# A change to a kernel

A Trainium2 kernel in raw Bass. Each change is traced through the code before it is run; then its result is given, and at the end why.

## The inputs

From the reference program:

~~~python
D_MODEL = 2048
BATCH = 1
SEQ = 256
DEPTH = 1
CHUNK = 64
EPS = 1e-6
POOL_WIDTH = 1024
POOL_WINDOWS = (2, 4, 8, 16)
N_POOL_GROUPS = 4
POOL_GROUP = POOL_WIDTH // N_POOL_GROUPS
N_Q_HEADS = 16
N_KV_HEADS = 4
HEAD_DIM = 64
ATTN_WIDTH = N_Q_HEADS * HEAD_DIM
KV_WIDTH = N_KV_HEADS * HEAD_DIM
WINDOW = 128
WINDOW_CHUNKS = WINDOW // CHUNK
CONV_WIDTH = 1024
CONV_KERNEL = 31
N_BRANCHES = 3
IN_SPLITS = (POOL_WIDTH, POOL_WIDTH, ATTN_WIDTH, KV_WIDTH, KV_WIDTH, ATTN_WIDTH,
             CONV_WIDTH, CONV_WIDTH, CONV_WIDTH, N_BRANCHES * D_MODEL)
IN_WIDTH = 2 * POOL_WIDTH + 2 * ATTN_WIDTH + 2 * KV_WIDTH + 3 * CONV_WIDTH + N_BRANCHES * D_MODEL
kernel_name = "hybrid_pool_swa_conformer_parallel"
_drawn_inputs = setup_inputs
def setup_inputs(seed: int = 0) -> dict:
    key = jax.random.key(seed)
    ks = jax.random.split(key, 20)
    f32 = jnp.float32
    def nrm(k, shape, scale):
        return jax.random.normal(k, shape, f32) * scale
    L, D = DEPTH, D_MODEL
    return {
        "x": nrm(ks[0], (BATCH, SEQ, D), 1.0),
        "c": nrm(ks[1], (BATCH, D), 1.0),
        "norm_g": 1.0 + nrm(ks[2], (L, D), 0.05),
        "w_ada": nrm(ks[3], (L, D, 3 * D), 0.5 * D ** -0.5),
        "b_ada": nrm(ks[4], (L, 3 * D), 0.01),
        "w_in": nrm(ks[5], (L, D, IN_WIDTH), D ** -0.5),
        "pool_w": nrm(ks[6], (L, N_POOL_GROUPS, POOL_GROUP, POOL_GROUP), POOL_GROUP ** -0.5),
        "pool_scale": 1.0 + nrm(ks[7], (L, POOL_WIDTH), 0.1),
        "attn_sink": nrm(ks[8], (L, N_Q_HEADS), 1.0),
        "conv_dw": nrm(ks[9], (L, CONV_KERNEL, CONV_WIDTH), CONV_KERNEL ** -0.5),
        "conv_dw_b": nrm(ks[10], (L, CONV_WIDTH), 0.01),
        "conv_ln_g": 1.0 + nrm(ks[11], (L, CONV_WIDTH), 0.05),
        "conv_ln_b": nrm(ks[12], (L, CONV_WIDTH), 0.01),
        "conv_pw": nrm(ks[13], (L, CONV_WIDTH, CONV_WIDTH), CONV_WIDTH ** -0.5),
        "w_branch_pool": nrm(ks[14], (L, POOL_WIDTH, D), POOL_WIDTH ** -0.5),
        "w_branch_attn": nrm(ks[15], (L, ATTN_WIDTH, D), ATTN_WIDTH ** -0.5),
        "w_branch_conv": nrm(ks[16], (L, CONV_WIDTH, D), CONV_WIDTH ** -0.5),
        "w_out": nrm(ks[17], (L, D, D), D ** -0.5),
        "final_g": 1.0 + nrm(ks[18], (D,), 0.05),
    }
def setup_inputs(seed=0):
    import zlib
    import numpy as np
    out = dict(_drawn_inputs(seed))
    spreads = {}
    factors = {'norm_g': 6.072,
     'b_ada': 8.0,
     'pool_scale': 5.814,
     'attn_sink': 8.0,
     'conv_dw_b': 64.0,
     'conv_ln_g': 49.522,
     'conv_ln_b': 200.0}
    for name, (base, spread) in spreads.items():
        noise = np.random.default_rng([zlib.crc32(name.encode()), seed]).standard_normal(out[name].shape)
        drawn = base * np.exp(spread * noise) if base else spread * noise
        out[name] = __import__('jax').numpy.asarray(drawn.astype(out[name].dtype))
    for name, factor in factors.items():
        out[name] = (out[name] * factor).astype(out[name].dtype)
    return out
~~~

## The kernel

This version passes the check below. Parts that the changes do not touch are left out, as marked.

~~~python
import concourse.bass as bass
from concourse import mybir
from contextlib import ExitStack
P = 128
D_MODEL, SEQ = 2048, 256
TH = SEQ // P
KT = D_MODEL // P
COLS = 512
PK = 4
RING = 4
EPS = 1e-6
BRANCH = 1024
BT = BRANCH // P
TAPS = 31
HEADS, KV_HEADS, HEAD_DIM = 16, 4, 64
GROUP = HEADS // KV_HEADS
CHUNK = 64
WINDOWS = (2, 4, 8, 16)
PAD = 16
SLOT = TAPS - 1 + SEQ
COL_POOL_U, COL_POOL_Z, COL_Q, COL_KV, COL_ATTN_Z = 0, 1024, 2048, 3072, 3584
COL_CONV_A, COL_CONV_B, COL_CONV_Z, COL_GATES = 4608, 5632, 6656, 7680
MASKED = -1e30
V_NORM_G, V_B_ADA, V_POOL_SCALE, V_DW_B, V_LN_G, V_LN_B, V_ROWS = 0, 16, 48, 56, 64, 72, 80
CHUNKS = [("a0", 4), ("b0", 4), ("a1", 4), ("b1", 4), ("u0", 4), ("u1", 4), ("zp0", 4), ("zp1", 4),
# ... lines 26 to 30 left out
OPEN = ("a0", "b0", "a1", "b1", "u0", "u1", "zp0")
QUARTERS = 4
WIDTH = len(OPEN)
OPENING = WIDTH * QUARTERS
STAY = 2
TURNING = ("o0", "o1")
START = sum(_pieces for _, _pieces in CHUNKS) - 4 * PK
NUM, CHUNK_OF, END = {}, {}, {}
# ... lines 39 to 46 left out
    _m += _pieces
    if _name != "a1":
        NUM[_name] = _n
        _n += 1
M_END = _m
DOTS, TILES = 5, 3
ROWS = TILES * P
LOADS = [("dot", 0, _i) for _i in range(DOTS)] + [("rows", 0, _i) for _i in range(4)]
DOTS_AT = [{2: (0,), 3: (1,), 4: (2, 3), 5: (4,)}] + [{2: (0,), 3: (1, 2), 4: (3,), 5: (4,)}] * 2
for _k in range(QUARTERS):
    for _j in range(WIDTH):
        LOADS += [("weights", WIDTH * _k + _j, 0)]
        if _k + 1 < QUARTERS:
            _row = _j - (1 if _k else 2)
            LOADS += [("rows", _k + 1, _row)] * (0 <= _row < 4) + [("dot", _k + 1, _i) for _i in DOTS_AT[_k].get(_j, ())]
GATE_AFTER = tuple(107 + 7 * _q + _i for _q in range(4) for _i in (0, 1, 3, 4))
for _m in range(OPENING, M_END):
    LOADS += [("weights", _m, 0)]
    if _m in GATE_AFTER:
        LOADS += [("gate", *divmod(GATE_AFTER.index(_m), 4))]
LOAD_OF = {load: g for g, load in enumerate(LOADS)}
RAWS = 6
SLOT_OF, BEFORE = [], []
_last = {_s: -1 for _s in range(RAWS)}
for _g in range(len(LOADS)):
    _s = _g % RAWS if _g <= LOAD_OF["weights", WIDTH * (QUARTERS - 1), 0] else min(range(RING), key=_last.get)
    SLOT_OF.append(_s)
    BEFORE.append(_last[_s])
    _last[_s] = _g
def load_of(m):
    return LOAD_OF["weights", m, 0]
def landed(g):
    return sum(16 for s, load in zip(SLOT_OF[:g + 1], LOADS) if s == SLOT_OF[g])
def shifts(g):
    return sum(load[0] == "rows" for load in LOADS[:g + 1])
def raws(g):
    return g + 1 - shifts(g)
HALVED = (1, WIDTH - 2, WIDTH - 1, WIDTH)
TAPS_AT = {m: 4 for m in range(27, 89)}
QUAD = 32
TURNS = ("glu0", "u0", "u1", "glu1", "z0", "q0", "q1", "z1", "m0", "m1", "m2", "m3")
def program(nc, a, out):
    F32 = mybir.dt.float32
    F32R = mybir.dt.float32r
    ALU = mybir.AluOpType
    ACT = mybir.ActivationFunctionType
    AX = mybir.AxisListType.X
    SHARE = 1280
    base = 16512
    KB = 1024
    def at(name, shape, dt, offset):
        return nc.alloc_sbuf_tensor_at(name, shape, dt, offset=base + offset)
    act_h = at("act_h", [P, KT, SEQ], F32R, 0)
    act_l = at("act_l", [P, KT, SEQ], F32R, 16 * KB)
    wh = at("wh", [P, RING, PK, COLS], F32R, 32 * KB)
    wl = at("wl", [P, RING, PK, COLS], F32R, 64 * KB)
    raw = [at(f"raw{s}", [P, PK, COLS], F32, offset * KB) for s, offset in enumerate((96, 104, 112, 120, 128, 184))]
    raw_rows = [at(f"raw_rows{s}", [P, PK, ROWS], F32, offset * KB) for s, offset in enumerate((96, 104, 112, 120, 128, 184))]
    square_out = at("square_out", [P, D_MODEL], F32, 144 * KB)
    h_tmp = at("h_tmp", [P, PK, SEQ], F32, 136 * KB)
    x_chan = at("x_chan", [P, KT, SEQ], F32, 144 * KB)
    x_tok = [at("x_tok0", [P, D_MODEL], F32, 160 * KB), at("x_tok1", [P, D_MODEL], F32, 192 * KB)]
    c_row = at("c_row", [P, D_MODEL], F32, 168 * KB)
    c_diagonal = at("c_diagonal", [P, KT, P], F32, 136 * KB)
    shift_rows = at("shift_rows", [P, COLS], F32, 178 * KB)
    c_wide = at("c_wide", [P, KT, QUAD], F32, 180 * KB)
    part = {name: at(f"part_{name}", [P, TH, COLS], F32, offset * KB)
            for name, offset in (("a1", 192), ("b1", 196), ("u0", 160), ("u1", 164), ("zp0", 140))}
    conv_slots = at("conv_slots", [P, BT + 2, SLOT], F32, 128 * KB)
    conv_low = at("conv_low", [P, BT + 2, SLOT], F32R, 128 * KB)
    conv_acc = conv_slots[:, 0:BT, 0:SEQ]
    ln_rstd = at("ln_rstd", [P, SEQ], F32, 140 * KB)
    ln_newton = at("ln_newton", [P, SEQ], F32, 141 * KB)
    squares = at("squares", [P, BT, SEQ], F32, 176 * KB)
    c_h = at("c_h", [P, BT, SEQ], F32R, 176 * KB)
    c_l = conv_low[:, 0:BT, 0:SEQ]
    glu_a = [at("glu_a0", [P, TH, COLS], F32, 184 * KB), part["a1"]]
    glu_b = at("glu_b", [P, TH, COLS], F32, 188 * KB)
    pool_in = at("pool_in", [P, BT, PAD + SEQ], F32, 144 * KB)
    win_a = at("win_a", [P, 2, PAD + SEQ], F32, 144 * KB + 8704)
    win_b = at("win_b", [P, 2, PAD + SEQ], F32, 144 * KB + 10880)
    pool_silu = [part["zp0"], at("pool_silu1", [P, TH, COLS], F32, 188 * KB)]
    pool_w = at("pool_w", [P, 4, 2, SEQ], F32, 168 * KB)
    zs_pool = at("zs_pool", [P, TH, BRANCH], F32, 176 * KB)
    k_chan = at("k_chan", [P, KV_HEADS // 2, SEQ], F32, 140 * KB)
    q_chan = at("q_chan", [P, 2, GROUP, SEQ], F32, 144 * KB)
    probs = at("probs", [P, GROUP * SEQ], F32, 152 * KB)
# ... lines 134 to 137 left out
    kv_tok = at("kv_tok", [P, TH, COLS], F32, 196 * KB)
    blocks = {name: at(f"blocks_{name}", [P, 4, 4, TH, QUAD], F32, offset * KB)
              for name, offset in (("glu0", 176), ("u0", 180), ("u1", 184), ("glu1", 196), ("z0", 184), ("q0", 184), ("q1", 184), ("z1", 188),
                                   ("m0", 176), ("m1", 180), ("m2", 176), ("m3", 180))}
    scratch = {name: nc.dram_tensor(f"turned_{name}", (QUAD, 4, 4 * TH, 4, QUAD), F32, kind="Internal").ap()
# ... lines 143 to 152 left out
    ident = at("ident", [P, P], F32, 200 * KB)
    ones = at("ones", [P, P], F32, 200 * KB + 512)
    vec = at("vec", [P, V_ROWS], F32, 201 * KB)
    taps = at("taps", [P, TAPS * BT], F32, 201 * KB + 384)
    mask = at("mask", [P, P + SEQ], F32, 201 * KB + 1408)
    gate_sums = at("gate_sums", [P, COLS], F32, 201 * KB + 2944)
    gate_high = at("gate_high", [P, COLS], F32R, 201 * KB + 384)
# ... lines 160 to 185 left out
    with ctx:
        def bank(name, shape):
            return ctx.enter_context(nc.psum_tensor(name, shape, F32))
        def sem(name):
            return ctx.enter_context(nc.semaphore(name))
        acc = [bank("acc_even", [P, TH, COLS]), bank("acc_odd", [P, TH, COLS])]
        pa = bank("side_a", [P, 2 * COLS])
        pb = bank("side_b", [P, 2 * COLS])
        pa_tok = pa[:, :].rearrange("p (h c) -> p h c", h=TH)
        pb_tok = pb[:, :].rearrange("p (h c) -> p h c", h=TH)
        x_loaded = [sem("x_low_loaded"), sem("x_high_loaded")]
        vec_loaded, tap_loaded = sem("vec_loaded"), sem("tap_loaded")
        c_loaded, sink_loaded, pool_w_loaded = sem("c_loaded"), sem("sink_loaded"), sem("pool_w_loaded")
        gate_b_loaded, x_res_loaded, final_loaded = sem("gate_b_loaded"), sem("x_res_loaded"), sem("final_loaded")
        stored = sem("stored")
        loaded = [sem(f"loaded_{s}") for s in range(RAWS)]
        high_done = sem("high_done")
        raw_done = sem("raw_done")
        shift_done = sem("shift_done")
        used = sem("used")
        acc_free = [sem("acc_even_free"), sem("acc_odd_free")]
        pool_chain, dve_chain = sem("pool_chain"), sem("dve_chain")
        ident_ready, consts_ready, pads_ready = sem("ident_ready"), sem("consts_ready"), sem("pads_ready")
        counts_ready = sem("counts_ready")
        c_ready = sem("c_ready")
        c_spread, c_diagonal_ready = sem("c_spread"), sem("c_diagonal_ready")
        c_row_mm, c_row_ready = sem("c_row_multiplied"), sem("c_row_ready")
        half_high, half_low, first_products = sem("half_high"), sem("half_low"), sem("first_products_ready")
        first_loaded, first_high, first_low = sem("first_half_loaded"), sem("first_half_high"), sem("first_half_low")
        part_copied, part_added, part_done = sem("part_copied"), sem("part_added"), sem("part_done")
        part_silu = sem("part_silu")
        var_ready, root_ready = sem("var_ready"), sem("root_ready")
        x_squared, x_scaled = sem("x_squared"), sem("x_scaled")
        x_t, x_copied = sem("x_transposed"), sem("x_copied")
        shift_copied = sem("shift_copied")
        mod_t, mod_ready = sem("mod_transposed"), sem("mod_ready")
        h_full, h_high, h_ready = sem("h_full"), sem("h_high"), sem("h_ready")
        glu_ready = sem("glu_ready")
        conv_dve, ln_partial = sem("conv_dve"), sem("ln_partial")
        ln_summed, ln_centered, ln_squared = sem("ln_summed"), sem("ln_centered"), sem("ln_squared")
        ln_sq_summed, ln_scaled, ln_silu = sem("ln_sq_summed"), sem("ln_scaled"), sem("ln_silu")
        ln_high, ln_ready = sem("ln_high"), sem("ln_ready")
        pw_gated = sem("pw_gated")
        mixed_ready = sem("mixed_ready")
        pool_mm, pool_z_used = sem("pool_mm"), sem("pool_z_used")
# ... lines 231 to 249 left out
        SOURCE = {"a0": (w_in, COL_CONV_A), "a1": (w_in, COL_CONV_A + COLS), "b0": (w_in, COL_CONV_B),
# ... lines 251 to 263 left out
        def freed(name):
            return acc_free[NUM[name] % 2], NUM[name] // 2 + 1
        def sums_of(name):
            return acc[NUM[name] % 2] if name in NUM else pa_tok
        PARTS = WIDTH - STAY
        part_banks = [pa[:, 0:COLS], pa[:, COLS:2 * COLS], pb[:, COLS:2 * COLS]]
        def part_turn(m, h):
            return 2 * (PARTS * (m // WIDTH) + m % WIDTH - STAY) + h
        def x_side(b):
            return acc[b % 2][:, :, :].rearrange("p h (t s) -> p (h t) s", s=SEQ)
        UNITS = 2 * KV_HEADS
        PAIRS = GROUP // 2
        def unit_pair(u):
            return u // 4
        def unit_heads(u):
            for n in range(GROUP):
                j = n // PAIRS
                yield n, j, 2 * unit_pair(u) + j, PAIRS * (u // 2 % 2) + n % PAIRS
        def score_step(u):
            return 71 + 2 * u
        def gate_bank(q):
            return (pb, pa)[q // 2][:, bass.ts(q % 2, COLS)]
        def merged_tiles(j):
            return merged[:, :, bass.ts(j, COLS)].rearrange("p q (t s) -> p q t s", t=2)
        def halves_of(act, j):
            return act[:, 4 * j:4 * j + 4, :].rearrange("p (q t) s -> p q t s", q=2)
        @block.sync
        def _(sp):
            sp.dma_start(c_in, a["c"][0].rearrange("(p k) -> p k", k=KT)).then_inc(c_loaded, 16)
            for g, (kind, q, i) in enumerate(LOADS):
                if g == 1:
                    for h in range(TH):
# ... lines 296 to 307 left out
                else:
                    if kind == "dot":
                        dst, tiles = raw[SLOT_OF[g]][:, :, :].rearrange("p t c -> p (t c)"), a["ada_dots"][q, i]
                    else:
                        dst, tiles = raw_rows[SLOT_OF[g]][:, :, :], a["ada_rows"][q, i]
                    sp.dma_start(dst, tiles).then_inc(loaded[SLOT_OF[g]], 16)
                    continue
                first = 0
                if g in (load_of(0), load_of(WIDTH - 1)):
                    first = PK // 2
                    sp.dma_start(raw[SLOT_OF[g]][:, 0:first, :], tiles[:, 0:first, :]).then_inc(first_loaded, 16)
                sp.dma_start(raw[SLOT_OF[g]][:, first:PK, :], tiles[:, first:PK, :]).then_inc(loaded[SLOT_OF[g]], 16)
            for h in range(TH):
                for n in range(2):
                    cols = slice(SHARE // 2 * n, SHARE // 2 * (n + 1))
                    sp.wait_ge(out_ready, 2 * h + n + 1)
                    sp.dma_start(out_rows[:, h, cols], x_res[:, h, cols]).then_inc(stored, 16)
            sp.wait_ge(stored, 16 * 3 * TH)
        @block.gpsimd
        def _(pool):
            count = [0]
            def chained(ins):
                count[0] += 1
                ins.then_inc(pool_chain, 1)
                pool.wait_ge(pool_chain, count[0])
            chained(nc.gpsimd.memset(ident[:, :], 0.0))
            nc.gpsimd.affine_select(out=ident[:, :], in_=ident[:, :], compare_op=ALU.not_equal, fill=1.0,
                                    base=0, pattern=[[-1, P]], channel_multiplier=1).then_inc(ident_ready, 1)
            pool.dma_start(vec[:, :], a["vectors"]).then_inc(vec_loaded, 16)
            pool.dma_start(taps[:, :], a["conv_dw"]).then_inc(tap_loaded, 16)
            nc.gpsimd.iota(inv_count[:, 3, :], pattern=[[1, PAD]], base=1, channel_multiplier=0,
                           allow_small_or_imprecise_dtypes=True).then_inc(counts_ready, 1)
            nc.gpsimd.memset(ones[:, :], 1.0)
            chained(nc.gpsimd.memset(mask[:, :], 0.0))
            nc.gpsimd.memset(mask[0:CHUNK, CHUNK:P], MASKED)
            nc.gpsimd.memset(mask[0:CHUNK, P + 3 * CHUNK:P + 4 * CHUNK], MASKED)
            nc.gpsimd.memset(mask[CHUNK:P, P:P + CHUNK], MASKED).then_inc(consts_ready, 1)
            pool.wait_ge(h_ready, KT)
            pool.dma_start(sinks, a["attn_sink"][0, :].partition_broadcast(P)).then_inc(sink_loaded, 16)
            pool.dma_start(pool_w[:, :, :, :], a["pool_w"]
                           ).then_inc(pool_w_loaded, 16)
            nc.gpsimd.memset(conv_slots[:, 2:BT + 2, 0:TAPS - 1], 0.0)
            nc.gpsimd.memset(pool_in[:, :, 0:PAD], 0.0).then_inc(pads_ready, 1)
            def store_blocks(name):
                pool.wait_ge(blocks_ready, TURNS.index(name) + 1)
                for a_ in range(4):
                    pool.dma_start(scratch[name].rearrange("j b n a i -> j (b n) a i")[:, :, a_, :],
                                   blocks[name][QUAD * a_:QUAD * (a_ + 1), :, :, :, :].rearrange("j b t h i -> j (b t h) i")
                                   ).then_inc(blocks_stored, 16)
                pool.wait_ge(blocks_stored, 16 * 4 * (TURNS.index(name) + 1))
            def load_turned(name, dst):
                pool.dma_start(dst.rearrange("p t s -> p (t s)"), scratch[name].rearrange("j b n a i -> b j (n a i)")
                               ).then_inc(turned[name], 16)
            def load_rows(name, dst):
                for t in range(4):
                    pool.dma_start(dst[:, t, :], scratch[name].rearrange("j b (t h) a i -> t b j (h a i)", t=4)[t]
                                   ).then_inc(turned[name], 16)
            store_blocks("glu0")
            load_rows("glu0", conv_slots[:, 2:6, TAPS - 1:SLOT])
# ... lines 367 to 372 left out
            store_blocks("z0")
            pool.wait_ge(y_t, 2)
            load_turned("z0", zs_attn[:, 0:4, :])
            store_blocks("q0")
            pool.wait_ge(used, END["bp3"])
            load_turned("q0", q_chan[:, 0, :, :])
            store_blocks("q1")
            load_turned("q1", q_chan[:, 1, :, :])
            store_blocks("z1")
            load_turned("z1", zs_attn[:, 4:8, :])
            pool.wait_ge(used, END["pw1"])
            pool.dma_start(x_res[:, :, :], x_rows).then_inc(x_res_loaded, 16)
            pool.wait_ge(y_t, 4)
            pool.dma_start(gate_rows[:, :], a["b_ada"][0, 2 * D_MODEL:3 * D_MODEL].partition_broadcast(P)
                           ).then_inc(gate_b_loaded, 16)
            for j in range(4):
                store_blocks(f"m{j}")
                rows = scratch[f"m{j}"].rearrange("j b (q n) a i -> q b j (n a i)", q=2)
                for q in range(2):
                    pool.dma_start(merged[:, q, bass.ts(j, COLS)], rows[q]).then_inc(turned[f"m{j}"], 16)
            pool.dma_start(final_rows[:, :], a["final_g"].partition_broadcast(P)).then_inc(final_loaded, 16)
        @block.scalar
        def _(act):
            def split(m):
                if m < M_END:
# ... lines 398 to 407 left out
                    if m in HALVED:
                        nc.scalar.activation(wh[:, m % RING, low, :], raw[SLOT_OF[g]][:, low, :], ACT.Copy
                                             ).then_inc(half_high, 1)
                        act.wait_ge(loaded[SLOT_OF[g]], landed(g))
                        nc.scalar.activation(wh[:, m % RING, rest, :], raw[SLOT_OF[g]][:, rest, :], ACT.Copy
                                             ).then_inc(high_done, 1)
                        return
                    nc.scalar.activation(wh[:, m % RING], raw[SLOT_OF[g]][:, :, :], ACT.Copy).then_inc(high_done, 1)
            def evacuate(name, dst, func):
                act.wait_ge(used, END[name])
                nc.scalar.activation(dst, sums_of(name)[:, :, :], func).then_inc(acc_free[NUM[name] % 2], 1)
            def spread(dst, src, ready, count, signal):
                act.wait_ge(ready, count)
                nc.scalar.activation(dst, src, ACT.Copy).then_inc(signal, 1)
            def by_tiles(bank_):
                return bank_[:, :].rearrange("p (t s) -> p t s", t=4)
# ... lines 424 to 435 left out
            def copy_shift(q):
                spread(shift_rows[:, 0:ROWS], pb[:, 0:ROWS], shift_done, 4 * (q + 1), shift_copied)
            def first_split_tile(t):
                act.wait_ge(first_loaded, 16)
                nc.scalar.activation(wh[:, 0, t, :], raw[SLOT_OF[load_of(0)]][:, t, :], ACT.Copy).then_inc(first_high, 1)
            def first_split_rest():
                g = load_of(0)
                tiles = slice(PK // 2, PK)
                act.wait_ge(loaded[SLOT_OF[g]], landed(g))
                nc.scalar.activation(wh[:, 0, tiles, :], raw[SLOT_OF[g]][:, tiles, :], ACT.Copy).then_inc(high_done, 1)
            def modulate_tile(t):
                act.wait_ge(first_products, 1)
                act.wait_ge(mod_ready, 1)
                nc.scalar.activation(act_h[:, t, :], h_tmp[:, t, :], ACT.Identity, bias=mod_shift[:, t:t + 1]
                                     ).then_inc(h_high, 1)
            def modulate_second():
                act.wait_ge(mod_ready, 2)
                act.wait_ge(h_ready, PK)
                for t in range(PK):
                    last = nc.scalar.activation(act_h[:, PK + t, :], x_chan[:, PK + t, :], ACT.Identity,
                                                scale=mod_scale[:, t:t + 1], bias=mod_shift[:, t:t + 1])
                last.then_inc(h_high, PK)
            def modulate(q):
                act.wait_ge(mod_ready, q + 1)
                act.wait_ge(h_ready, PK * q)
                for t in range(PK):
                    last = nc.scalar.activation(h_tmp[:, t, :], x_chan[:, PK * q + t, :], ACT.Identity,
                                                scale=mod_scale[:, t:t + 1], bias=mod_shift[:, t:t + 1])
                last.then_inc(h_full, 1)
                act.wait_ge(h_full, q - 1)
                nc.scalar.activation(act_h[:, PK * q:PK * q + PK, :], h_tmp[:, :, :], ACT.Copy).then_inc(h_high, PK)
            def keep(m):
                act.wait_ge(used, m + 1)
                for h in range(TH):
                    nc.scalar.activation(part[CHUNK_OF[m][0]][:, h, :], part_banks[part_turn(m, h) % 3], ACT.Copy
                                         ).then_inc(part_copied, 1)
# ... lines 472 to 503 left out
            def softmax_exp(u):
                width = P * (u % 2 + 1)
                act.wait_ge(max_ready, u + 1)
                for g in range(GROUP):
                    cols = slice(g * width, (g + 1) * width)
                    nc.scalar.activation(probs[:, cols], probs[:, cols], ACT.Exp, bias=neg_max[:, g:g + 1],
                                         accum_out=denom[:, g:g + 1])
                nc.scalar.activation(sink_exp, sink_exp, ACT.Exp).then_inc(exp_done, 1)
            def copy_probs(u):
                width = COLS * (u % 2 + 1)
                act.wait_ge(probs_td, u + 1)
                nc.scalar.activation(probs_t[:, :, :].rearrange("p k c -> p (k c)")[:, 0:width],
                                     pb[:, 0:width], ACT.Copy).then_inc(probs_copied, 1)
            def take_heads(name, dst, func):
                act.wait_ge(used, END[name])
                for h in range(TH):
                    last = nc.scalar.activation(
                        dst[:, h, :].rearrange("p (g k d) -> p k g d", k=2, g=GROUP),
                        sums_of(name)[:, h, :].rearrange("p (k g d) -> p k g d", k=2, g=GROUP), func)
                last.then_inc(acc_free[NUM[name] % 2], 1)
            def attention_high(p):
                act.wait_ge(attn_ready, 4 * (p + 1))
                act.wait_ge(scores_done, UNITS)
                nc.scalar.activation(y_h[:, 4 * p:4 * p + 4, :], zs_attn[:, 4 * p:4 * p + 4, :], ACT.Copy
                                     ).then_inc(y_high, 1)
            def gate_sigmoid(name, buffer, merges):
                if merges:
                    act.wait_ge(merged_ready, merges)
                evacuate(name, gate_sig[buffer][:, :, :], ACT.Sigmoid)
            def square_result(j, h, ready):
                act.wait_ge(res_ready, ready)
                if j or h:
                    act.wait_ge(res_squared, TH * j + h)
                res = out_tmp[:, h, :] if j == 3 else x_res[:, h, bass.ts(j, COLS)]
                nc.scalar.activation(square_dump, res, ACT.Square,
                                     accum_out=out_sums[:, 4 * h + j:4 * h + j + 1]).then_inc(res_squared, 1)
# ... lines 540 to 647 left out
        def _(dve):
            count = [0]
            def chained(ins):
                count[0] += 1
                ins.then_inc(dve_chain, 1)
                dve.wait_ge(dve_chain, count[0])
            def split(m):
# ... lines 655 to 662 left out
                elif m < M_END:
                    dve.wait_ge(high_done, m + 1)
                    nc.vector.tensor_tensor(wl[:, m % RING], raw[SLOT_OF[load_of(m)]][:, :, :],
                                            wh[:, m % RING].bitcast(F32), ALU.subtract).then_inc(raw_done, 1)
                    if M_END - RING <= m + 2 < M_END:
                        gate_weights(m + 2)
            def gate_weights(m):
                g = load_of(m)
                dve.wait_ge(loaded[SLOT_OF[g]], landed(g))
                dve.wait_ge(gate_added, QUARTERS)
                weights = raw[SLOT_OF[g]][:, :, :]
                row = gate_rows[:, 3 * COLS:D_MODEL].unsqueeze(1).broadcast_to([P, PK, COLS])
                nc.vector.tensor_tensor(weights, weights, row, ALU.mult).then_inc(weights_gated, 1)
            def low_halves(number, dst_h, dst_l, src):
                dve.wait_ge(y_high, number)
                nc.vector.tensor_tensor(dst_l, src[:, :].rearrange("p (t s) -> p t s", t=4),
                                        dst_h.bitcast(F32), ALU.subtract).then_inc(y_ready, 1)
            def turn_blocks(name, src):
                for h in range(TH):
                    last = nc.vector.transpose(blocks[name][:, :, :, h, :].rearrange("p b t i -> p t b i"),
                                               src[:, h, :].rearrange("p (t b j) -> p t b j", t=4, b=4))
                last.then_inc(blocks_ready, 1)
            def inverse_root(root, var, tmp, number):
                dve.wait_ge(root_ready, number)
                chained(nc.vector.reciprocal(root, root))
                chained(nc.vector.scalar_tensor_tensor(tmp, root, -0.5, root, ALU.mult, ALU.mult))
                chained(nc.vector.tensor_tensor(tmp, tmp, var, ALU.mult))
                chained(nc.vector.scalar_tensor_tensor(root, tmp, 1.5, root, ALU.add, ALU.mult))
            def vectors():
                dve.wait_ge(vec_loaded, 16)
                dve.wait_ge(tap_loaded, 16)
                scale_b = vec[:, V_B_ADA + KT:V_B_ADA + 2 * KT]
                chained(nc.vector.tensor_scalar(scale_b, scale_b, 1.0, None, ALU.add))
            def dot(q, i):
                g = LOAD_OF["dot", q, i]
                dve.wait_ge(loaded[SLOT_OF[g]], landed(g))
                w = raw[SLOT_OF[g]][:, :, :].rearrange("p t c -> p (t c)")
                nc.vector.scalar_tensor_tensor(w, w, 1.0, c_row[:, :], ALU.mult, ALU.mult,
                                               accum_out=dot_sums[:, i:i + 1]).then_inc(raw_done, 1)
            def spread_c():
                dve.wait_ge(ident_ready, 1)
                nc.vector.tensor_tensor(c_diagonal[:, :, :], ident[:, :].unsqueeze(1).broadcast_to([P, KT, P]),
                                        c_act.unsqueeze(2).broadcast_to([P, KT, P]), ALU.mult
                                        ).then_inc(c_diagonal_ready, 1)
                for b in range(2):
                    dve.wait_ge(c_row_mm, b + 1)
                    nc.vector.tensor_copy(c_row[:, 2 * COLS * b:2 * COLS * (b + 1)],
                                          acc[b][:, :, :].rearrange("p h c -> p (h c)")).then_inc(c_row_ready, 1)
                dve.wait_ge(c_row_ready, 2)
            def first_split_rest():
                tiles = slice(PK // 2, PK)
                dve.wait_ge(high_done, 1)
                nc.vector.tensor_tensor(wl[:, 0, tiles, :], raw[SLOT_OF[load_of(0)]][:, tiles, :],
                                        wh[:, 0, tiles, :].bitcast(F32), ALU.subtract).then_inc(raw_done, 1)
            def first_split_tile(t):
                dve.wait_ge(first_high, t + 1)
                nc.vector.tensor_tensor(wl[:, 0, t, :], raw[SLOT_OF[load_of(0)]][:, t, :], wh[:, 0, t, :].bitcast(F32),
                                        ALU.subtract).then_inc(first_low, 1)
            def modulation_columns(q):
                k = PK * q
                dve.wait_ge(mod_t, q + 1)
                if q:
                    dve.wait_ge(h_high, PK * q)
                    scale_part(q)
                dve.wait_ge(raw_done, raws(LOAD_OF["dot", q, DOTS - 1]))
                groups = pb[:, 0:ROWS].rearrange("p (t g r) -> p t g r", t=TILES, g=PK)[:, :, :, 0]
                chained(nc.vector.tensor_reduce(shift_sums[:, 1:PK], groups, AX, ALU.add))
                nc.vector.tensor_tensor(mod_shift, shift_sums, vec[:, V_B_ADA + k:V_B_ADA + k + 4], ALU.add
                                        ).then_inc(mod_ready, 1)
            def scale_part(q):
                k = PK * q
                dve.wait_ge(raw_done, raws(LOAD_OF["dot", q, DOTS - 1]))
                chained(nc.vector.tensor_tensor(mod_scale, dot_sums[:, 0:PK], vec[:, V_B_ADA + KT + k:V_B_ADA + KT + k + 4],
                                                ALU.add))
                return nc.vector.tensor_tensor(mod_scale, mod_scale, vec[:, V_NORM_G + k:V_NORM_G + k + 4], ALU.mult)
            def first_scaled():
                dve.wait_ge(x_copied, 1)
                for t in range(PK):
                    last = nc.vector.tensor_scalar(h_tmp[:, t, :], x_chan[:, t, :], mod_scale[:, t:t + 1], None, ALU.mult)
                last.then_inc(first_products, 1)
            def hidden_tile(t):
                dve.wait_ge(first_products, 1)
                dve.wait_ge(mod_ready, 1)
                dve.wait_ge(h_high, t + 1)
                nc.vector.scalar_tensor_tensor(act_l[:, t, :], h_tmp[:, t, :], mod_shift[:, t:t + 1],
                                               act_h[:, t, :].bitcast(F32), ALU.add, ALU.subtract).then_inc(h_ready, 1)
            def hidden_full():
                dve.wait_ge(mod_ready, 2)
                dve.wait_ge(h_ready, PK)
                for t in range(PK):
                    last = nc.vector.tensor_scalar(h_tmp[:, t, :], x_chan[:, PK + t, :], mod_scale[:, t:t + 1],
                                                   mod_shift[:, t:t + 1], ALU.mult, ALU.add)
                chained(last)
            def hidden_low(q):
                dve.wait_ge(h_high, PK * (q + 1))
                nc.vector.tensor_tensor(act_l[:, PK * q:PK * q + PK, :], h_tmp[:, :, :],
                                        act_h[:, PK * q:PK * q + PK, :].bitcast(F32), ALU.subtract).then_inc(h_ready, PK)
            def add_part(m):
                total = part[CHUNK_OF[m][0]]
                dve.wait_ge(used, m + 1)
                dve.wait_ge(part_copied, 2 * PARTS)
                for h in range(TH):
                    nc.vector.tensor_tensor(total[:, h, :], part_banks[part_turn(m, h) % 3], total[:, h, :], ALU.add
                                            ).then_inc(part_added, 1)
            def last_part(name):
                total = part[name][:, :, :]
                dve.wait_ge(used, END[name])
                dve.wait_ge(part_added, 4 * PARTS)
                ins = nc.vector.tensor_tensor(total, sums_of(name)[:, :, :], total, ALU.add)
                if name in NUM:
                    ins.then_inc(acc_free[NUM[name] % 2], 1)
                    dve.wait_ge(*freed(name))
                    nc.vector.engine_nop().then_inc(part_done, 1)
                else:
                    ins.then_inc(part_done, 1)
            dve.wait_ge(c_ready, 1)
            nc.vector.tensor_copy(c_wide[:, :, :], c_act.unsqueeze(2).broadcast_to([P, KT, QUAD])).then_inc(c_spread, 1)
            spread_c()
            dot(0, 0)
# ... lines 782 to 801 left out
            def window_counts():
                dve.wait_ge(counts_ready, 1)
                for g in range(4):
                    chained(nc.vector.tensor_scalar(inv_count[:, g, :], inv_count[:, 3, :], float(WINDOWS[g]), None,
                                                    ALU.min))
                chained(nc.vector.reciprocal(inv_count[:, :, :], inv_count[:, :, :]))
# ... lines 808 to 886 left out
            def pool_gated(i):
                half = zs_pool[:, :, bass.ts(i, COLS)]
                dve.wait_ge(pool_mm, i + 1)
                if i:
                    dve.wait_ge(*freed("zp1"))
                else:
                    dve.wait_ge(part_silu, 2)
                nc.vector.tensor_tensor(half, (pb_tok, pa_tok)[i], pool_silu[i][:, :, :], ALU.mult
                                        ).then_inc(pool_z_used, 1)
            def score_max(u):
                width = P * (u % 2 + 1)
                scores = pa[:, :].rearrange("p (g k) -> p g k", g=GROUP)[:, :, 0:width]
                masked = probs[:, 0:GROUP * width].rearrange("p (g k) -> p g k", g=GROUP)
                shown = mask[:, 0:P] if u % 2 == 0 else mask[:, P:P + SEQ]
                first = 2 * GROUP * unit_pair(u)
                sink = sinks[:, first:first + 2 * GROUP].rearrange("p (j g) -> p j g", j=2)
                sink = sink[:, :, PAIRS * (u // 2 % 2):PAIRS * (u // 2 % 2 + 1)]
                highest = row_max.rearrange("p (j g) -> p j g", j=2)
                dve.wait_ge(scores_done, u + 1)
                if u:
                    dve.wait_ge(probs_td, u)
                else:
                    dve.wait_ge(sink_loaded, 16)
                    dve.wait_ge(consts_ready, 1)
                nc.vector.scalar_tensor_tensor(masked, scores, HEAD_DIM ** -0.5,
                                               shown.unsqueeze(1).broadcast_to([P, GROUP, width]),
                                               ALU.mult, ALU.add).then_inc(scores_read, 1)
                dve.wait_ge(scores_read, u + 1)
                chained(nc.vector.tensor_reduce(row_max, masked, AX, ALU.max))
                chained(nc.vector.tensor_tensor(highest, highest, sink, ALU.max))
                nc.vector.tensor_tensor(sink_exp.rearrange("p (j g) -> p j g", j=2), sink, highest, ALU.subtract)
                nc.vector.tensor_scalar(neg_max, row_max, -1.0, None, ALU.mult).then_inc(max_ready, 1)
            def normalize(u):
                width = P * (u % 2 + 1)
                dve.wait_ge(exp_done, u + 1)
                chained(nc.vector.tensor_tensor(denom, denom, sink_exp, ALU.add))
                chained(nc.vector.reciprocal(inv_den, denom))
                heads = probs[:, 0:GROUP * width].rearrange("p (g k) -> p g k", g=GROUP)
                nc.vector.tensor_tensor(heads, heads, inv_den.unsqueeze(2).broadcast_to([P, GROUP, width]), ALU.mult
                                        ).then_inc(probs_ready, 1)
            def attend(u):
                h, tile = u % 2, 4 * unit_pair(u) + PAIRS * (u // 2 % 2)
                dve.wait_ge(pv_done, u + 1)
                dve.wait_ge(turned[f"z{unit_pair(u)}"], 16)
                z = zs_attn[:, tile:tile + PAIRS, P * h:P * (h + 1)]
                nc.vector.tensor_tensor(z, pb[:, 0:PAIRS * P].rearrange("p (n q) -> p n q", n=PAIRS), z, ALU.mult
                                        ).then_inc(attn_ready, 1)
            def attention_low(p):
                tiles = slice(4 * p, 4 * p + 4)
                dve.wait_ge(y_high, 3 + p)
                dve.wait_ge(probs_td, UNITS)
                nc.vector.tensor_tensor(y_l[:, tiles, :], zs_attn[:, tiles, :], y_h[:, tiles, :].bitcast(F32), ALU.subtract
                                        ).then_inc(y_ready, 1)
# ... lines 940 to 955 left out
            def gate_piece(q, i):
# ... lines 957 to 960 left out
                for t in range(PK):
                    column, src = c_act[:, PK * i + t:PK * i + t + 1], raw[SLOT_OF[g]][:, t, :]
                    if i == 0 and t == 0:
                        last = nc.vector.tensor_scalar(gate_sums[:, :], src, column, None, ALU.mult)
# ... lines 965 to 972 left out
            def residual(j):
                name, cols = f"o{j}", bass.ts(j, COLS)
                dve.wait_ge(used, END[name])
                if j:
                    dve.wait_ge(res_ready, j)
                nc.vector.tensor_tensor(out_tmp[:, :, :], sums_of(name)[:, :, :],
                                        gate_rows[:, cols].unsqueeze(1).broadcast_to([P, TH, COLS]), ALU.mult
                                        ).then_inc(acc_free[NUM[name] % 2], 1)
                dve.wait_ge(*freed(name))
                nc.vector.tensor_tensor(x_res[:, :, cols], x_res[:, :, cols], out_tmp[:, :, :], ALU.add
                                        ).then_inc(res_ready, 1)
            def scale_result(j):
                cols = bass.ts(j, COLS)
                if j == 0:
                    dve.wait_ge(final_loaded, 16)
                dve.wait_ge(res_squared, TH * (j + 1))
                nc.vector.tensor_tensor(x_res[:, :, cols], x_res[:, :, cols],
                                        final_rows[:, cols].unsqueeze(1).broadcast_to([P, TH, COLS]), ALU.mult)
# ... lines 991 to 1143 left out
        def _(pe):
            def products(lhs_h, lhs_l, k, slot, i, sums, h, begin, end):
                tokens = slice(P * h, P * (h + 1))
                xh, xl = lhs_h[:, k, tokens], lhs_l[:, k, tokens]
                nc.tensor.matmul(sums, xh, wh[:, slot, i, :], start=begin, stop=False)
                nc.tensor.matmul(sums, xh, wl[:, slot, i, :], start=False, stop=False)
                return nc.tensor.matmul(sums, xl, wh[:, slot, i, :], start=False, stop=end)
            def split_ready(m, i):
                if m in HALVED and i == 0:
                    pe.wait_ge(half_low, HALVED.index(m) + 1)
                elif i == (PK // 2 if m in HALVED else 0):
                    pe.wait_ge(raw_done, raws(load_of(m)))
            def piece(lhs_h, lhs_l, k0, m, sums, first, last):
                for i in range(PK):
                    split_ready(m, i)
                    for h in range(TH):
                        ins = products(lhs_h, lhs_l, k0 + i, m % RING, i, sums[:, h, :], h,
                                       first and i == 0, last and i == PK - 1)
                ins.then_inc(used, 1)
            def first_piece(sums):
                for i in range(PK):
# ... lines 1165 to 1168 left out
                    if i == 0:
                        pe.wait_ge(h_high, 1)
                        for h in range(TH):
                            tokens = act_h[:, 0, P * h:P * (h + 1)]
                            nc.tensor.matmul(sums[:, h, :], tokens, wh[:, 0, 0, :], start=True, stop=False)
                            nc.tensor.matmul(sums[:, h, :], tokens, wl[:, 0, 0, :], start=False, stop=False)
                        pe.wait_ge(h_ready, 1)
                        for h in range(TH):
                            nc.tensor.matmul(sums[:, h, :], act_l[:, 0, P * h:P * (h + 1)], wh[:, 0, 0, :],
                                             start=False, stop=False)
                        continue
                    pe.wait_ge(h_ready, i + 1)
                    for h in range(TH):
                        ins = products(act_h, act_l, i, 0, i, sums[:, h, :], h, False, False)
                ins.then_inc(used, 1)
            def transpose4(dst, src, ready):
                for t in range(4):
                    for h in range(TH):
                        ins = nc.tensor.transpose(dst[:, SEQ * t + P * h:SEQ * t + P * (h + 1)],
                                                  src(h, t), ident[:, :])
                ins.then_inc(ready, 1)
            def block_of(buf, col=0):
                return lambda h, t: buf[:, h, col + P * t:col + P * (t + 1)]
            def shift_piece(q, i):
                g = LOAD_OF["rows", q, i]
                pe.wait_ge(loaded[SLOT_OF[g]], landed(g))
                if q and i == 0:
                    pe.wait_ge(mod_ready, q)
                for t in range(PK):
                    rows = slice(QUAD * t, QUAD * (t + 1))
                    ins = nc.tensor.matmul(pb[rows, 0:ROWS], c_wide[:, PK * i + t, :], raw_rows[SLOT_OF[g]][:, t, :],
                                           start=(i == 0), stop=(i == 3), tile_position=(0, QUAD * t))
                ins.then_inc(shift_done, 1)
            def modulation(q):
                pe.wait_ge(shift_copied, q + 1)
                for t in range(TILES):
                    ins = nc.tensor.transpose(pb[:, P * t:P * (t + 1)], shift_rows[:, P * t:P * (t + 1)], ident[:, :])
                ins.then_inc(mod_t, 1)
# ... lines 1207 to 1219 left out
            def x_transposes(b):
                if b >= 2:
                    pe.wait_ge(x_copied, b - 1)
                dst = x_side(b)
                for t in range(4):
                    for h in range(TH):
                        ins = nc.tensor.transpose(dst[:, t, P * h:P * (h + 1)],
                                                  x_tok[h][:, COLS * b + P * t:COLS * b + P * (t + 1)], ident[:, :])
                ins.then_inc(x_t, 1)
            pe.wait_ge(c_diagonal_ready, 1)
            pe.wait_ge(consts_ready, 1)
            for b in range(2):
                for n in range(2):
# ... lines 1233 to 1246 left out
            def busy(columns):
                nc.tensor.matmul(pa[:, COLS:COLS + columns], ident[:, :], x_tok[0][:, 0:columns], start=True, stop=True)
# ... lines 1249 to 1258 left out
            for k in range(QUARTERS - 1):
                if k:
                    pe.wait_ge(h_ready, PK * (k + 1))
                for j in range(WIDTH):
                    m = WIDTH * k + j
# ... lines 1264 to 1272 left out
                    if row == 4:
                        modulation(k + 1)
            pe.wait_ge(h_ready, KT)
            def pool_mix(i):
                pe.wait_ge(mixed_ready, i + 1)
# ... lines 1278 to 1303 left out
            def unit_transpose(u):
                h = u % 2
                width = P * (h + 1)
                pe.wait_ge(probs_ready, u + 1)
                if u:
                    pe.wait_ge(attn_ready, u)
                for kt in range(h + 1):
                    for g in range(GROUP):
                        ins = nc.tensor.transpose(pb[:, COLS * kt + P * g:COLS * kt + P * (g + 1)],
                                                  probs[:, g * width + P * kt:g * width + P * (kt + 1)], ident[:, :])
                ins.then_inc(probs_td, 1)
            def unit_values(u):
                h = u % 2
                pe.wait_ge(probs_copied, u + 1)
                for kt in range(h + 1):
                    for j in range(2):
                        first = SEQ + HEAD_DIM * (2 * unit_pair(u) + j)
                        ins = nc.tensor.matmul(pb[HEAD_DIM * j:HEAD_DIM * (j + 1), 0:PAIRS * P],
                                               kv_tok[:, kt, first:first + HEAD_DIM],
                                               probs_t[:, kt, PAIRS * P * j:PAIRS * P * (j + 1)],
                                               start=(kt == 0), stop=(kt == h), tile_position=(0, HEAD_DIM * j))
                ins.then_inc(pv_done, 1)
            def column_sums(dst, ready):
                nc.tensor.matmul(dst, ones[:, :], ln_stat[:, :], start=True, stop=True).then_inc(ready, 1)
            for m in range(OPENING - WIDTH, M_END - RING):
                name, i, pieces = CHUNK_OF[m]
# ... lines 1330 to 1404 left out
_INPUTS = ["x", "c", "b_ada", "ada_dots", "ada_rows", "ada_gate", "w_in", "pool_w", "attn_sink", "conv_dw", "conv_pw", "w_branch_pool",
           "w_branch_attn", "w_branch_conv", "w_out", "final_g", "vectors"]
def tiles_of(w):
    k, n = w.shape[1:]
    return w.reshape(k // (PK * P), PK, P, n // COLS, COLS).transpose(3, 0, 2, 1, 4)
# ... lines 1410 to 1412 left out
    def rows_of(name, rows):
        return laid[name][0, 0:P * rows].reshape(rows, P)
# ... lines 1415 to 1428 left out
def kernel(**inputs):
# ... lines 1430 to 1434 left out
    for name in _INPUTS:
        array = np.ascontiguousarray(laid[name])
        arrays[f"in_{name}"] = array
        args[name] = nc.dram_tensor(f"in_{name}", array.shape, mybir.dt.from_np(array.dtype),
                                    kind="ExternalInput").ap()
    out = nc.dram_tensor("out", (1, SEQ, D_MODEL), mybir.dt.float32, kind="ExternalOutput").ap()
# ... lines 1441 to 1444 left out
~~~

## The check

Each version is built for the chip and then run in the instruction-level simulator with its race detector on. The run must end, and the outputs must be finite and agree with the reference within bounds. A version can fail by a data race, a semaphore race, a deadlock, NaN or inf, wrong values, a read of memory that it has not written, or a refusal by the build. The simulator fills memory that was never written with NaN and refuses most reads of bytes that still belong to an earlier tile. The race detector takes semaphore waits and drains, with what follows from them, as order. Queue order serves between TensorE's matmuls and transposes, except in the row-tile case below; on another engine it does not order a compute instruction's write after an earlier compute instruction's read, whatever the distance. It also counts as data races, when nothing orders them, two engines on one PSUM bank and 32-partition quadrant, reads included; two matmuls from different row tiles of one tiling mode into one bank and quadrant; and two Pool instructions in which different Q7 cores both read or both write the same 16 partitions, the cores being counted from each operand's start partition. A wait on an engine's compute instruction covers its earlier compute instructions. Most reads of SBUF or PSUM bytes last written under another tensor's name are refused, padding included.

## Change 1, to the kernel above

~~~diff
--- before.py
+++ after.py
@@ -65,7 +65,7 @@
     if _m in GATE_AFTER:
         LOADS += [("gate", *divmod(GATE_AFTER.index(_m), 4))]
 LOAD_OF = {load: g for g, load in enumerate(LOADS)}
-RAWS = 6
+RAWS = 7
 SLOT_OF, BEFORE = [], []
 _last = {_s: -1 for _s in range(RAWS)}
 for _g in range(len(LOADS)):
@@ -100,16 +100,16 @@
     act_l = at("act_l", [P, KT, SEQ], F32R, 16 * KB)
     wh = at("wh", [P, RING, PK, COLS], F32R, 32 * KB)
     wl = at("wl", [P, RING, PK, COLS], F32R, 64 * KB)
-    raw = [at(f"raw{s}", [P, PK, COLS], F32, offset * KB) for s, offset in enumerate((96, 104, 112, 120, 128, 184))]
-    raw_rows = [at(f"raw_rows{s}", [P, PK, ROWS], F32, offset * KB) for s, offset in enumerate((96, 104, 112, 120, 128, 184))]
+    raw = [at(f"raw{s}", [P, PK, COLS], F32, offset * KB) for s, offset in enumerate((96, 104, 112, 120, 128, 184, 176))]
+    raw_rows = [at(f"raw_rows{s}", [P, PK, ROWS], F32, offset * KB) for s, offset in enumerate((96, 104, 112, 120, 128, 184, 176))]
     square_out = at("square_out", [P, D_MODEL], F32, 144 * KB)
     h_tmp = at("h_tmp", [P, PK, SEQ], F32, 136 * KB)
     x_chan = at("x_chan", [P, KT, SEQ], F32, 144 * KB)
     x_tok = [at("x_tok0", [P, D_MODEL], F32, 160 * KB), at("x_tok1", [P, D_MODEL], F32, 192 * KB)]
     c_row = at("c_row", [P, D_MODEL], F32, 168 * KB)
     c_diagonal = at("c_diagonal", [P, KT, P], F32, 136 * KB)
-    shift_rows = at("shift_rows", [P, COLS], F32, 178 * KB)
-    c_wide = at("c_wide", [P, KT, QUAD], F32, 180 * KB)
+    shift_rows = at("shift_rows", [P, ROWS], F32, 201 * KB + 1408)
+    c_wide = at("c_wide", [P, KT, QUAD], F32, 201 * KB + 2944)
     part = {name: at(f"part_{name}", [P, TH, COLS], F32, offset * KB)
             for name, offset in (("a1", 192), ("b1", 196), ("u0", 160), ("u1", 164), ("zp0", 140))}
     conv_slots = at("conv_slots", [P, BT + 2, SLOT], F32, 128 * KB)
@@ -206,6 +206,7 @@
         acc_free = [sem("acc_even_free"), sem("acc_odd_free")]
         pool_chain, dve_chain = sem("pool_chain"), sem("dve_chain")
         ident_ready, consts_ready, pads_ready = sem("ident_ready"), sem("consts_ready"), sem("pads_ready")
+        mask_ready = sem("mask_ready")
         counts_ready = sem("counts_ready")
         c_ready = sem("c_ready")
         c_spread, c_diagonal_ready = sem("c_spread"), sem("c_diagonal_ready")
@@ -337,12 +338,13 @@
             pool.dma_start(taps[:, :], a["conv_dw"]).then_inc(tap_loaded, 16)
             nc.gpsimd.iota(inv_count[:, 3, :], pattern=[[1, PAD]], base=1, channel_multiplier=0,
                            allow_small_or_imprecise_dtypes=True).then_inc(counts_ready, 1)
-            nc.gpsimd.memset(ones[:, :], 1.0)
+            nc.gpsimd.memset(ones[:, :], 1.0).then_inc(consts_ready, 1)
+            pool.wait_ge(h_ready, KT)
             chained(nc.gpsimd.memset(mask[:, :], 0.0))
             nc.gpsimd.memset(mask[0:CHUNK, CHUNK:P], MASKED)
             nc.gpsimd.memset(mask[0:CHUNK, P + 3 * CHUNK:P + 4 * CHUNK], MASKED)
-            nc.gpsimd.memset(mask[CHUNK:P, P:P + CHUNK], MASKED).then_inc(consts_ready, 1)
-            pool.wait_ge(h_ready, KT)
+            nc.gpsimd.memset(mask[CHUNK:P, P:P + CHUNK], MASKED).then_inc(mask_ready, 1)
+            pool.wait_ge(mask_ready, 1)
             pool.dma_start(sinks, a["attn_sink"][0, :].partition_broadcast(P)).then_inc(sink_loaded, 16)
             pool.dma_start(pool_w[:, :, :, :], a["pool_w"]
                            ).then_inc(pool_w_loaded, 16)
@@ -907,7 +909,7 @@
                     dve.wait_ge(probs_td, u)
                 else:
                     dve.wait_ge(sink_loaded, 16)
-                    dve.wait_ge(consts_ready, 1)
+                    dve.wait_ge(mask_ready, 1)
                 nc.vector.scalar_tensor_tensor(masked, scores, HEAD_DIM ** -0.5,
                                                shown.unsqueeze(1).broadcast_to([P, GROUP, width]),
                                                ALU.mult, ALU.add).then_inc(scores_read, 1)
~~~

### Trace

1. The diff in order.
 - `RAWS` goes from 6 to 7, which touches `SLOT_OF`, `BEFORE`, `landed` and the list `loaded`.
 - `raw` and `raw_rows` gain a seventh buffer at 176 KB.
 - `shift_rows` becomes `[P, ROWS]` at 201 KB + 1408.
 - `c_wide` moves to 201 KB + 2944.
 - A semaphore `mask_ready` is added.
 - `consts_ready` is now raised by the memset of `ones`. The mask memsets move behind `pool.wait_ge(h_ready, KT)`, raise `mask_ready`, and Pool waits on it.
 - `score_max` waits on `mask_ready`.

2. Load numbering.
 - Dots (0,·) are g0-4 and rows (0,·) are g5-8. Weights 0 is g9, w1 g10, w2 g11, rows(1,0) g12, dot(1,0) g13, w3 g14, and w4 g17.
 - Further on, rows(1,2) is g18, w6 g24, w7 g25, and w14 g41.
 - In the third turn: w15 g42, rows(3,0) g43, w16 g44, rows(3,1) g45, dot(3,0) g46, w17 g47, rows(3,2) g48, dots g49-50, w18 g51, rows(3,3) g52, dot(3,3) g53, w19 g54, dot(3,4) g55, w20 g56, w21 g57.
 - The modulo rule holds through g57. Slot 6 therefore takes g6, 13, 20, 27, 34, 41, 48, 55.
 - After g57 only slots 0-3 are chosen. Their last uses are 56, 57, 51, 52, so w22 (g58) takes slot 2, then 3, 0, 1.
 - `BEFORE`, `landed` and the semaphore list derive from the same tables. `raws` and `shifts` count loads regardless of slot.

3. Can two loads count on one `loaded` semaphore at once? A slot's reload is meant to follow its previous reader through `BEFORE`. The issuing waits are among the lines left out (296-307) and the diff does not alter them. Every reader (`dot`, `shift_piece`, the printed splits) waits for `landed(g)` or for something following it, so a wait for the reader covers the arrival. Both kinds of predecessor occurred with six slots too (g6 follows dot g0, g11 follows rows g5). Nothing printed depends on the number six.

4. Does the shared `first_loaded` survive? Loads g9 and g24 both raise it, and `first_split_tile` waits for 16. Load g24 now sits in slot 3, whose predecessor is g17 (w4), instead of rows g18. Freedom of g17 means `raw_done` at `raws(17)`. DVE produces these in load order, behind `first_split_rest`, which waits `high_done` 1. ScalarE raises that after its wait for `first_loaded` 16. The second 16 cannot arrive before the first wait is met.

5. Bytes of the new buffer. It spans 176 to 184 KB. `c_row` is 2048 × 4 = 8 KB at 168 and ends exactly at 176. `raw5` begins at 184. The old `shift_rows` (178) and `c_wide` (180) have left. Declarations in the left-out ranges cannot be inspected; the printed early tensors do not intersect. Later users there whose declarations are printed are `blocks["glu0"]`, `blocks["u0"]`, `squares`, `c_h`, `zs_pool`, and `blocks["m0"]` onward.

6. Could a later user meet the last load in slot 6? That load is g55, dot(3,4), whose DVE instruction both reads and writes `raw6` and raises `raw_done`. `modulation_columns(3)` waits `raw_done` for exactly that load. `h_ready` 16 follows through `mod_ready` 4, `h_high` 16 and `hidden_low(3)`. The glu blocks need finished a0 and b0 sums, whose last pieces are 21 and 22, after `pe.wait_ge(h_ready, KT)`. That closes it for the first of these users and so for the rest.

7. The other slots have new last users too.
 - Slot 4 (128-136 KB) now ends with g53, dot(3,3). Pool's memset of `conv_slots[:, 2:BT + 2, 0:TAPS - 1]` falls in those bytes after `h_ready` 16, which follows `raw_done` of all dots.
 - Slot 5 (184-192 KB) now ends with g54, w19. `glu_a0` at 184 holds a0, complete only with piece 21. The TensorE has by then waited `raw_done` for w19, which follows both ScalarE's read and DVE's subtraction. Ordered.

8. Names. Each reload writes `raw6` whole for dots and weights, or all of `raw_rows6` for rows, and the reader uses the name just loaded. A w14 read at g41 follows its own DMA under `raw6`. No read crosses names.

9. `shift_rows` at 201 KB + 1408: 384 × 4 = 1536 bytes, ending at 2944, exactly the range of `mask`. `taps` ends at 384 + 992 = 1376. `copy_shift` writes `[:, 0:ROWS]` and `modulation` transposes three 128-column tiles, 384 columns, so the narrower shape is enough. The printed uses go no further.

10. Mask memsets against `shift_rows`. The last use is the TensorE transpose in `modulation(3)`. Its `mod_t` 4 leads to `modulation_columns(3)`, `mod_ready` 4, `modulate(3)`, `h_high` 16 and `h_ready` 16. The four `hidden_tile` calls give 4, and three groups of `PK` give the other 12. Pool waits for 16 before its first mask write, so both ScalarE's write and TensorE's read are earlier. Mask reads then find bytes written under `mask`.

11. `c_wide` at 201 KB + 2944: 16 × 32 × 4 = 2048 bytes, ending at 4992, exactly `gate_sums`. Base 16512 plus 201 KB plus 4992 is 227328, below 229376. DVE writes it at the start, raising `c_spread`. Its last read is `shift_piece(3, 3)`, upstream of `mod_t` 4. `gate_sums` is written by `gate_piece` for loads placed after m = 107; its head is left out, but the first write of `gate_sums` is DVE's `tensor_scalar` after DVE's own wait for `mod_t` 4. Ordered.

12. `consts_ready`. TensorE's opening wait needs `ones`, and the memset of `ones` now raises it directly. If the opening still needed `mask`, Pool's wait on `h_ready` would close a cycle; the printed opening uses `ident`, guarded by `ident_ready` through `c_diagonal_ready`, and `ones`. The only printed reader of `mask` is `score_max`, which now waits `mask_ready`. No cycle.

13. Pool's own cores. `mask[CHUNK:P, ...]` starts at partition 64, so its cores are counted from there, unlike the full memset's. The full memset is `chained`, hence waited on first. The two lower memsets cover partitions 0-63 only. `pool.wait_ge(mask_ready, 1)` then stands before the `conv_slots` memset. The Trainium skill's GPSIMD page says consecutive Pool instructions are no barrier between cores and asks for a completion wait; both places have one.

14. `score_max(0)` waits `mask_ready`, raised on the last memset, which covers the earlier ones. Later overwriting by `gate_high` at 384 to 2432 keeps its place relative to the mask reads. Two more semaphores come out of the 256 on the core, of which some are reserved.

15. Weighing. No fault follows from the printed lines. The riskiest new access is Pool's mask memset over `shift_rows`, closed by `pool.wait_ge(h_ready, KT)` now placed ahead of it. Residual doubt lies in unseen small tensors around 176-178 KB, 182-184 KB and 201 KB + 2944. The forecast is that the version passes.

Verdict before the run: it passes the check (chance of passing: 86 in 100).

### Result

The version passed the check.

## Why change 1 passed

A near version failed with a data race:

~~~text
RaceCondition: Serialization hazard (Pool instruction with Q7 core 0 writing SBUF partitions 64-79 then Pool instruction with Q7 core 4 writing SBUF partitions 64-79): the earlier instruction is Pool instruction #15 and engine Pool is only synchronized with Pool instructions through #12 when the current instruction issues; two Q7 cores both reading, or both writing, the same 16 SBUF partitions at the same time can corrupt data and hang the Pool engine (seen on trn2 hardware). Make the Pool engine wait for the earlier instruction's completion before it issues the current one.
Earlier instruction:
[cut]
~~~

From that version to this one:

~~~diff
--- before.py
+++ after.py
@@ -345,4 +345,5 @@
             nc.gpsimd.memset(mask[0:CHUNK, P + 3 * CHUNK:P + 4 * CHUNK], MASKED)
             nc.gpsimd.memset(mask[CHUNK:P, P:P + CHUNK], MASKED).then_inc(mask_ready, 1)
+            pool.wait_ge(mask_ready, 1)
             pool.dma_start(sinks, a["attn_sink"][0, :].partition_broadcast(P)).then_inc(sink_loaded, 16)
             pool.dma_start(pool_w[:, :, :, :], a["pool_w"]
~~~

The weak point is Pool's order. `nc.gpsimd.memset(mask[CHUNK:P, P:P + CHUNK], MASKED)` starts at partition 64, so core 0 writes 64-79. The next Pool memset, on `conv_slots`, starts at partition 0, so core 4 writes 64-79. The deciding rule, from the message and the check, is that two cores writing the same 16 partitions need a completion wait or an explicit drain between them. `pool.wait_ge(mask_ready, 1)` is that wait.

In the earlier kernel `consts_ready` was raised by the last mask memset. TensorE waited on it before the work that led to `h_ready`, and `pool.wait_ge(h_ready, KT)` stood after the mask memsets. The change moves that wait in front of them, so it no longer covers them.

The near version differs only in lacking the new wait. Its message puts core 0 of Pool instruction #15 against core 4, with Pool synchronized through #12. Likely #12 is the `chained` memset of `mask` and #15 the one at partition 64; the later one is likely the `conv_slots` memset, since its text is cut.

The `h_ready` wait also orders the mask writes after the last use of `shift_rows`. A version without it was not run.

On a chip. No chip run of this version is shown, and a pass in the simulator leaves that open.

The trace in hindsight. Step 13 decided it: start partition 64, then the wait before `conv_slots`. Step 15 instead ranked the `shift_rows` overlap as riskiest.

Step 7 is false in "falls in those bytes": the strips for indices 8 and 9 start 9152 and 10296 bytes past 128 KB, beyond the 8192 of `raw4` and inside `h_tmp`. They are ordered too, as `hidden_low(3)` reads `h_tmp` before `h_ready` reaches 16.

Step 12 is unsupported in "the printed opening uses `ident`" and "`ones`": the operands of the opening matmuls are left out, and as an operand on TensorE `ident` is printed only in helpers such as `busy`.

Step 3 is false in "Every reader": ScalarE's `first_split_tile` reads its half after `first_loaded` alone, and only `first_split_rest` waits for `landed(g)`. Step 3 also rests on the left-out issuing waits, and step 10 on left-out callers. The pass settles, in the simulator, the doubts over unseen tensors and those waits.

To carry over. When a wait moves ahead of Pool memsets, check whether it also separated them from a later Pool instruction with another start partition; count the Q7 cores from each operand's start and find a completion wait between the two.
